# A change to a kernel

A Trainium2 kernel in Tile. Each change is traced through the code before it is run; then its result is given, and at the end why.

## The inputs

From the reference program:

~~~python
D_MODEL = 1024
BATCH = 1
SEQ = 1024
DEPTH = 1
DEC_BATCH = 1
DEC_SEQ = 32
PAST_LEN = 512
CHUNK = 64
D_MIX = D_MODEL
D_CONV = D_MIX // 2
D_RET = D_MIX - D_CONV
N_RET_HEADS = 4
HEAD_DIM = D_RET // N_RET_HEADS
CONV_WIDTH = 31
D_FF = 2816
ROPE_THETA = 10000.0
EPS = 1e-6
D_IN = 2 * D_CONV + 4 * D_RET
kernel_name = "hybrid_conformer_retention_stream_step"
_first_inputs = setup_inputs
_narrow_inputs = setup_inputs
~~~

The reference program's inputs, by name, type and shape:

~~~text
x_prompt: float32 [1, 1024, 1024]
x_sample: float32 [1, 32, 1024]
state_conv: float32 [1, 1, 30, 512]
state_ret: float32 [1, 1, 4, 128, 128]
ffn1_norm_pre: float32 [1, 1024]
ffn1_w_gate: float32 [1, 1024, 2816]
ffn1_w_up: float32 [1, 1024, 2816]
ffn1_w_down: float32 [1, 2816, 1024]
ffn1_norm_post: float32 [1, 1024]
mix_norm_pre: float32 [1, 1024]
w_in: float32 [1, 1024, 3072]
conv_w: float32 [1, 31, 512]
conv_b: float32 [1, 512]
conv_ln_g: float32 [1, 512]
conv_ln_b: float32 [1, 512]
ret_gn_g: float32 [1, 512]
w_out: float32 [1, 1024, 1024]
mix_norm_post: float32 [1, 1024]
ffn2_norm_pre: float32 [1, 1024]
ffn2_w_gate: float32 [1, 1024, 2816]
ffn2_w_up: float32 [1, 1024, 2816]
ffn2_w_down: float32 [1, 2816, 1024]
ffn2_norm_post: float32 [1, 1024]
~~~

## The kernel

This version passes the check below.

~~~python
import heapq
from contextlib import ExitStack
import numpy as np
import concourse.bass as bass
import concourse.tile as tile
from concourse import mybir
from concourse._compat import with_exitstack
F32 = mybir.dt.float32
F32R = mybir.dt.float32r
AF = mybir.ActivationFunctionType
ALU = mybir.AluOpType
P = 128
D = 1024
KD = D // P
FF = 2816
NF = FF // P
TS = 32
TP = 1024
T = TS + TP
PAST = 512
CH = [(0, 416), (416, 384), (800, 256)]
RCH = [[(0, TS), (32, P), (160, P), (288, P)], [(0, P), (128, P), (256, P)], [(0, P), (128, P)]]
GAP = 30
LCH = [(0, 446), (446, 384), (830, 256)]
LGR = [[(0, P), (128, P), (256, P), (384, 62)], RCH[1], RCH[2]]
NCV = 4
CW = 31
H = 4
EPS = 1e-6
GROUPS = [[0, 1, 2], [3, 4, 5], [6, 7, 8], [9, 10, 11], [12, 13, 14], [15, 16, 17], [18, 19], [20, 21]]
GAMMA = [1.0 - 2.0 ** (-5 - h) for h in range(H)]
VEC = {}
_o = 0
for _n, _w in (("f1pre", 8), ("f1post", 8), ("mpre", 8), ("mpost", 8), ("f2pre", 8), ("f2post", 8),
               ("cw", NCV * CW), ("cb", NCV), ("lg", NCV), ("lb", NCV), ("gn", H), ("zc", H), ("ex", H)):
    VEC[_n] = _o
    _o += _w
NVEC = _o
TB = 4
NWL = 7
TAP = 1.5
RT = (2.5, 6.0, 1.0, 4.0)
@with_exitstack
def layer_kernel(ctx: ExitStack, tc: tile.TileContext, a: dict, o: dict):
    nc = tc.nc
    PS = bass.MemoryType.PSUM
    cst = ctx.enter_context(tc.tile_pool(name="cst", bufs=1))
    wsp = ctx.enter_context(tc.tile_pool(name="wsp", bufs=6))
    raw = ctx.enter_context(tc.tile_pool(name="raw", bufs=2))
    yp = ctx.enter_context(tc.tile_pool(name="yp", bufs=1))
    act = ctx.enter_context(tc.tile_pool(name="act", bufs=17))
    tmp = ctx.enter_context(tc.tile_pool(name="tmp", bufs=2))
    sml = ctx.enter_context(tc.tile_pool(name="sml", bufs=2))
    psm = ctx.enter_context(tc.tile_pool(name="psm", bufs=4, space=PS))
    pss = ctx.enter_context(tc.tile_pool(name="pss", bufs=2, space=PS))
    drm = ctx.enter_context(tc.tile_pool(name="drm", bufs=1, space=bass.MemoryType.DRAM))
    vec = cst.tile([P, NVEC], F32, name="vec")
    idn = cst.tile([P, P], F32, name="idn")
    idh = cst.tile([P, P], F32, name="idh")
    one = cst.tile([P, P], F32, name="one")
    mhalf = cst.tile([P, 4], F32, name="mhalf")
    on512 = cst.tile([P, P], F32, name="on512")
    rcol = [cst.tile([P, 4], F32, name=f"rcol{c}") for c in range(len(CH))]
    rbc = [cst.tile([P, n], F32, name=f"rbc{c}") for c, (_, n) in enumerate(CH)]
    uid = [0]
    def nm(s):
        uid[0] += 1
        return f"{s}_{uid[0]}"
    now = [0.0]
    pend = []
    def later(dt, fn):
        uid[0] += 1
        heapq.heappush(pend, (now[0] + dt, uid[0], fn))
    def advance(dt):
        now[0] += dt
        while pend and pend[0][0] <= now[0]:
            heapq.heappop(pend)[2]()
    def step():
        t, _, fn = heapq.heappop(pend)
        now[0] = max(now[0], t)
        fn()
    def flush():
        while pend:
            step()
    def col(name, i):
        return vec[:, VEC[name] + i:VEC[name] + i + 1]
    def weight(src, eng=None):
        r = raw.tile([P, KD, P], F32, name=nm("raw"), tag="raw")
        nc.sync.dma_start(out=r, in_=src.rearrange("p (k c) -> p k c", k=KD))
        hi = wsp.tile([P, KD, P], F32R, name=nm("whi"), tag="wh")
        lo = wsp.tile([P, KD, P], F32R, name=nm("wlo"), tag="wl")
        nc.scalar.activation(hi, r, AF.Copy)
        (eng or nc.gpsimd).tensor_tensor(lo, r, hi, ALU.subtract)
        return hi, lo
    def xtile(c, dt, s):
        return act.tile([P, CH[c][1]], dt, name=nm(s), tag=f"x{c}")
    def ttile(n, s, tag="t"):
        return tmp.tile([P, LCH[0][1]], F32, name=nm(s), tag=tag, bufs=TB if tag == "t" else 1 if tag == "dg" else 2)[:, :n]
    def gemm(ps, wx):
        last = len(wx) - 1
        n = ps.shape[1]
        for i, ((wh, wl), (xh, xl)) in enumerate(wx):
            nc.tensor.matmul(ps, wh, xh, start=i == 0, stop=False)
            nc.tensor.matmul(ps, wh, xl, start=False, stop=False)
            nc.tensor.matmul(ps, wl, xh, start=False, stop=i == last)
            advance(3 * (n / 2400 + 0.0025))
    def ytile(c, k, s):
        return yp.tile([P, CH[c][1]], F32, name=nm(s), tag=f"y{c}_{k}")
    def proj(c, w, xn, s):
        while len(xn[c]) < KD or None in xn[c]:
            step()
        p = mmt(CH[c][1], s)
        gemm(p, [((w[0][:, k], w[1][:, k]), xn[c][k]) for k in range(KD)])
        return p
    def mmt(n, s):
        return psm.tile([P, 512], F32, name=nm(s), tag="mm")[:, :n]
    def stt(n, s, tag="st"):
        return pss.tile([P, 512], F32, name=nm(s), tag=tag)[:, :n]
    def norm(ss, n, groups, inv, ident, done, rpre=None, rout=None, dt=(1.0, 2.5)):
        def first():
            m = len(groups)
            sp = stt(4, "sp")
            for j, (r0, w) in enumerate(groups):
                e = min(r0 + P, n)
                nc.tensor.matmul(sp[:e - r0, j:j + 1], ss[:, r0:e], one[:, 0:1], start=True, stop=True)
            full = [(P, 0, m)] if min(w for _, w in groups[-1:]) == P else [(P, 0, m - 1), (groups[-1][1], m - 1, m)]
            v = sml.tile([P, 4], F32, name=nm("v"), tag="v")
            r = rout if rout is not None else sml.tile([P, 4], F32, name=nm("r"), tag="r")
            for w, j0, j1 in full:
                vv, ss_, rr = v[:w, j0:j1], sp[:w, j0:j1], r[:w, j0:j1]
                if rpre is not None:
                    rp = rpre[:w, j0:j1]
                    t = sml.tile([P, 4], F32, name=nm("v2"), tag="v2")[:w, j0:j1]
                    nc.vector.tensor_tensor(t, ss_, rp, ALU.mult)
                    nc.vector.tensor_tensor(t, t, rp, ALU.mult)
                    ss_ = t
                nc.vector.tensor_scalar(vv, ss_, inv, EPS, ALU.mult, ALU.add)
                nc.gpsimd.tensor_tensor(rr, vv, mhalf[:w, j0:j1], ALU.pow)
                if rpre is not None:
                    nc.vector.tensor_tensor(rr, rr, rp, ALU.mult)
            dg = ttile(n, "dg", "dg")
            runs = []
            for j, (r0, w) in enumerate(groups):
                if runs and runs[-1][2] == w:
                    runs[-1][3] += 1
                else:
                    runs.append([j, r0, w, 1])
            for j, r0, w, k in runs:
                nc.vector.tensor_tensor(
                    dg[:w, r0:r0 + k * w].rearrange("p (j i) -> p j i", j=k),
                    ident[:w, None, :w].to_broadcast([w, k, w]),
                    r[:w, j:j + k, None].to_broadcast([w, k, w]),
                    ALU.mult,
                )
            def second():
                bc = stt(n, "bc", "op")
                for _, r0, w, k in runs:
                    nc.tensor.matmul(bc[:, r0:r0 + k * w], one[:w, :], dg[:w, r0:r0 + k * w], start=True, stop=True)
                done(bc)
            later(dt[1], second)
        later(dt[0], first)
    def square(s, t, n):
        if s is None:
            s = ttile(n, "ss", "ss")
            nc.scalar.activation(s, t, AF.Square)
        else:
            q = ttile(n, "sq")
            nc.scalar.activation(q, t, AF.Square)
            nc.vector.tensor_tensor(s, s, q, ALU.add)
        return s
    def split_x(c, xs, g, k):
        hi = xtile(c, F32R, "xh")
        lo = xtile(c, F32R, "xl")
        nc.scalar.activation(hi, xs, AF.Copy, scale=col(g, k))
        nc.vector.scalar_tensor_tensor(lo, xs, col(g, k), hi, ALU.mult, ALU.subtract)
        return hi, lo
    def pre_norm(c, ss):
        n = CH[c][1]
        norm(ss, n, RCH[c], 1.0 / D, idn, lambda bc: nc.scalar.activation(rbc[c], bc, AF.Copy), rout=rcol[c])
    def load_x(c, src):
        o0, n = CH[c]
        xs = []
        for k in range(KD):
            t = xtile(c, F32, "x")
            nc.sync.dma_start(out=t, in_=src[k, :, o0:o0 + n])
            xs.append(t)
        return xs
    def post_norm(c, ss, ys, xs, g, half, dst, gpre, rpre, nxt):
        o0, n = CH[c]
        def done(bc):
            s2 = None
            for k in range(KD):
                nc.vector.scalar_tensor_tensor(ys[k], ys[k], col(g, k), bc, ALU.mult, ALU.mult)
                (nc.vector if gpre is None and k % 2 else nc.gpsimd).tensor_tensor(xs[k], xs[k], ys[k], ALU.add)
                nc.sync.dma_start(out=dst[k, :, o0:o0 + n], in_=xs[k])
                if gpre:
                    nxt[c].append(split_x(c, xs[k], gpre, k))
                    s2 = square(s2, xs[k], n)
            if gpre:
                pre_norm(c, s2)
        norm(ss, n, RCH[c], 1.0 / D, idh if half else idn, done, rpre=rpre)
    def glu_unit(c, wg, wu, xn, ffp):
        n = CH[c][1]
        pg = proj(c, wg, xn, "pg")
        tg = ttile(n, "tg", "sg")
        nc.vector.tensor_tensor(tg, pg, rbc[c], ALU.mult)
        pu = proj(c, wu, xn, "pu")
        sg = ttile(n, "sg")
        nc.scalar.activation(sg, tg, AF.Silu)
        h32 = ttile(n, "h32")
        nc.vector.tensor_tensor(h32, sg, pu, ALU.mult)
        hi = ffp.tile([P, n], F32R, name=nm("hh"), tag=f"hh{c}")
        lo = ffp.tile([P, n], F32R, name=nm("hl"), tag=f"hl{c}")
        nc.scalar.activation(hi, h32, AF.Copy)
        nc.vector.tensor_tensor(lo, h32, hi, ALU.subtract)
        return hi, lo
    def ffn(xn, wgu, wdn, res, gpost, dst, gpre, ffp):
        ys = [[None] * KD for _ in CH]
        nxt = [[] for _ in CH]
        for gi, grp in enumerate(GROUPS):
            hs = {}
            runs = [grp[:2]] + [[f] for f in grp[2:]] if gi == 0 else [[f] for f in grp]
            for run in runs:
                ws = [(weight(wgu[f, 0]), weight(wgu[f, 1])) for f in run]
                for c in range(len(CH)):
                    for f, (wg, wu) in zip(run, ws):
                        hs[f, c] = glu_unit(c, wg, wu, xn, ffp)
            wd = [weight(wdn[f]) for f in grp]
            last = gi == len(GROUPS) - 1
            if last:
                xs = [load_x(c, res) for c in range(len(CH))]
            for c, (o0, n) in enumerate(CH):
                ss = None
                for k in range(KD):
                    pd = mmt(n, "pd")
                    gemm(pd, [((w[0][:, k], w[1][:, k]), hs[f, c]) for f, w in zip(grp, wd)])
                    if gi == 0:
                        ys[c][k] = ytile(c, k, "y")
                        nc.scalar.activation(ys[c][k], pd, AF.Copy)
                    else:
                        nc.vector.tensor_tensor(ys[c][k], ys[c][k], pd, ALU.add)
                    if last:
                        ss = square(ss, ys[c][k], n)
                if last:
                    post_norm(c, ss, ys[c], xs[c], gpost, True, dst, gpre, rcol[c], nxt)
        return nxt
    def mixer(xn, mx):
        W = CW - 1 + TS + CW - 1 + TP
        msk = mx.tile([P, P], F32, name="msk")
        nc.sync.dma_start(out=msk, in_=a["msk"])
        cos, sin = [], []
        for c, (o0, n) in enumerate(CH):
            for lst, k, x in ((cos, 4, "cos"), (sin, 5, "sin")):
                t = ytile(c, k, x)
                nc.sync.dma_start(out=t, in_=a[x][:, o0:o0 + n])
                lst.append(t)
        rv = mx.tile([P, len(CH), 4, H], F32, name="rv")
        ut = []
        for i in range(NCV):
            u = mx.tile([P, W], F32, name=nm("u"), tag="uc", bufs=5)
            nc.sync.dma_start(out=u[:, 0:CW - 1], in_=a["sconv"][:, i, :])
            nc.gpsimd.memset(u[:, CW - 1 + TS:2 * (CW - 1) + TS], 0.0)
            ut.append(u)
        for i0 in (0, 2):
            pair = [(i, weight(a["wb"][i]), weight(a["wa"][i])) for i in (i0, i0 + 1)]
            for c, (o0, n) in enumerate(CH):
                for i, wb, wa in pair:
                    pb = proj(c, wb, xn, "pb")
                    tb = ttile(n, "tb", "sg")
                    nc.vector.tensor_tensor(tb, pb, rbc[c], ALU.mult)
                    pa = proj(c, wa, xn, "pa")
                    sg = ttile(n, "sgm")
                    nc.scalar.activation(sg, tb, AF.Sigmoid)
                    ta = ttile(n, "ta")
                    nc.vector.tensor_tensor(ta, pa, rbc[c], ALU.mult)
                    u = ut[i]
                    if c == 0:
                        nc.gpsimd.tensor_tensor(u[:, CW - 1:CW - 1 + TS], sg[:, :TS], ta[:, :TS], ALU.mult)
                        nc.gpsimd.tensor_tensor(u[:, 2 * (CW - 1) + TS:2 * (CW - 1) + n], sg[:, TS:], ta[:, TS:], ALU.mult)
                    else:
                        nc.gpsimd.tensor_tensor(u[:, 2 * (CW - 1) + o0:2 * (CW - 1) + o0 + n], sg, ta, ALU.mult)
            if i0 == 0:
                for c, (o0, n) in enumerate(CH):
                    nc.gpsimd.tensor_tensor(cos[c], cos[c], rbc[c], ALU.mult)
                    nc.gpsimd.tensor_tensor(sin[c], sin[c], rbc[c], ALU.mult)
                    for j, (_, L) in enumerate(RCH[c]):
                        nc.vector.tensor_scalar(rv[:L, c, j], vec[:L, VEC["zc"]:VEC["zc"] + H], rcol[c][:L, j:j + 1], None, ALU.mult)
        cv = []
        def conv():
            for i in range(NCV):
                u = ut[i]
                nc.sync.dma_start(out=o["convs"][:, i, :], in_=u[:, TS:TS + CW - 1])
                nc.sync.dma_start(out=o["convp"][:, i, :], in_=u[:, W - (CW - 1):])
                cc = mx.tile([P, W], F32, name=nm("cv"), tag="uc", bufs=5)[:, :W - (CW - 1)]
                w = VEC["cw"] + i * CW
                m = W - (CW - 1)
                nc.vector.tensor_scalar(cc, u[:, 0:m], vec[:, w:w + 1], col("cb", i), ALU.mult, ALU.add)
                yield
                for j in range(1, CW):
                    nc.vector.scalar_tensor_tensor(cc, u[:, j:j + m], vec[:, w + j:w + j + 1], cc, ALU.mult, ALU.add)
                    yield
                cv.append(cc)
        taps = conv()
        def tap():
            if next(taps, 0) is None:
                later(TAP, tap)
        tap()
        r32 = [[None] * len(CH) for _ in range(H)]
        S = {}
        cr = [[None] * KD for _ in CH]
        def retain(h, c, j, r0, L, t):
            smp = L == TS
            o0 = CH[c][0]
            q, k, v = (t[x][:, r0:r0 + L] for x in "qkv")
            def first():
                kp = stt(P, "kp")
                nc.tensor.transpose(kp[:L], k, idn)
                sp = stt(L, "spp")
                nc.tensor.matmul(sp[:L], k, q, start=True, stop=True)
                kt = sml.tile([P, P], F32, name=nm("kt"), tag="kt")
                nc.scalar.activation(kt[:L], kp[:L], AF.Copy, scale=float(GAMMA[h] ** L))
                vp = stt(P, "vp")
                nc.tensor.transpose(vp[:L], v, idn)
                vt = sml.tile([P, P], F32, name=nm("vt"), tag="vt")
                nc.scalar.activation(vt[:L], vp[:L], AF.Copy, scale=rv[:L, c, j, h:h + 1])
                sm = sml.tile([P, P], F32, name=nm("sm"), tag="sm")
                nc.vector.tensor_tensor(sm[:L, :L], sp[:L], msk[:L, :L], ALU.mult)
                later(RT[0], lambda: second(kt, vt, sm))
            def second(kt, vt, sm):
                if smp:
                    R = sml.tile([P, P], F32, name=nm("st0"), tag="st0", bufs=1)
                    nc.sync.dma_start(out=R, in_=a["sret"][:, h, :])
                else:
                    R = S.get(h)
                up = stt(P, "up")
                nc.tensor.matmul(up, kt[:L], vt[:L], start=True, stop=True)
                op = stt(P, "op", "op")
                nc.tensor.matmul(op[:L], sm[:L, :L], vt[:L], start=True, stop=R is None)
                if R is not None:
                    nc.tensor.matmul(op[:L], q, R, start=False, stop=True)
                Sn = sml.tile([P, P], F32, name=nm("S"), tag="S", bufs=3)
                if R is None:
                    nc.scalar.activation(Sn, up, AF.Copy)
                else:
                    nc.vector.scalar_tensor_tensor(Sn, R, float(GAMMA[h] ** L), up, ALU.mult, ALU.add)
                if smp:
                    nc.sync.dma_start(out=o["rets"][:, h, :], in_=Sn)
                else:
                    S[h] = Sn
                    if o0 + r0 + L == T:
                        nc.sync.dma_start(out=o["retp"][:, h, :], in_=Sn)
                bs = sml.tile([P, 6], F32, name=nm("bs"), tag="bs")
                mv = sml.tile([P, 2], F32, name=nm("mv"), tag="mv")
                nc.vector.bn_stats(bs[:L], op[:L])
                nc.vector.bn_aggr(mv[:L], bs[:L])
                rs = sml.tile([P, 2], F32, name=nm("rs"), tag="rs")
                nc.vector.tensor_scalar(rs[:L, 0:1], mv[:L, 1:2], vec[:L, VEC["ex"] + h:VEC["ex"] + h + 1], None, ALU.add)
                nc.gpsimd.tensor_tensor(rs[:L, 1:2], rs[:L, 0:1], mhalf[:L, 0:1], ALU.pow)
                on = sml.tile([P, P], F32, name=nm("on"), tag="on")
                nc.vector.tensor_scalar(on[:L], op[:L], mv[:L, 0:1], rs[:L, 1:2], ALU.subtract, ALU.mult)
                later(RT[1], lambda: third(on))
            def third(on):
                rp = stt(L, "rp")
                nc.tensor.transpose(rp, on[:L], idn[:L, :L])
                if r32[h][c] is None:
                    r32[h][c] = ytile(c, h, "r32")
                r = r32[h][c][:, r0:r0 + L]
                nc.vector.scalar_tensor_tensor(r, rp, col("gn", h), t["g"][:, r0:r0 + L], ALU.mult, ALU.mult)
                if j == len(RCH[c]) - 1 and h == H - 1:
                    for hh in range(H):
                        n = CH[c][1]
                        hi = xtile(c, F32R, "rh")
                        lo = xtile(c, F32R, "rl")
                        nc.scalar.activation(hi, r32[hh][c], AF.Copy)
                        nc.vector.tensor_tensor(lo, r32[hh][c], hi, ALU.subtract)
                        cr[c][NCV + hh] = (hi, lo)
            later(RT[2] + RT[3] * j, first)
        def conv_norm(c):
            l0, n = LCH[c]
            cs = [cv[i][:, l0:l0 + n] for i in range(NCV)]
            s = ttile(n, "cs", "ss")
            nc.gpsimd.tensor_tensor(s, cs[0], cs[1], ALU.add)
            nc.gpsimd.tensor_tensor(s, s, cs[2], ALU.add)
            nc.gpsimd.tensor_tensor(s, s, cs[3], ALU.add)
            def mean():
                mb = stt(n, "mb", "op")
                nc.tensor.matmul(mb, on512, s, start=True, stop=True)
                s2 = None
                for i in range(NCV):
                    nc.vector.tensor_tensor(cs[i], cs[i], mb, ALU.subtract)
                    s2 = square(s2, cs[i], n)
                norm(s2, n, LGR[c], 1.0 / (NCV * P), idn, scale)
            def scale(bc):
                for i in range(NCV):
                    cn = ttile(n, "cn")
                    nc.vector.tensor_tensor(cn, cs[i], bc, ALU.mult)
                    nc.scalar.activation(cn, cn, AF.Silu, scale=col("lg", i), bias=col("lb", i))
                    hi = xtile(c, F32R, "ch")
                    lo = xtile(c, F32R, "cl")
                    for d0, s0, m in ([(0, 0, TS), (TS, TS + GAP, n - TS - GAP)] if c == 0 else [(0, 0, n)]):
                        nc.scalar.activation(hi[:, d0:d0 + m], cn[:, s0:s0 + m], AF.Copy)
                        nc.vector.tensor_tensor(lo[:, d0:d0 + m], cn[:, s0:s0 + m], hi[:, d0:d0 + m], ALU.subtract)
                    cr[c][i] = (hi, lo)
            later(2.5, mean)
        for h in range(H):
            w = {x: weight(a["w" + x][h]) for x in "qkvg"}
            for c, (o0, n) in enumerate(CH):
                ts_ = {}
                for x in "qkvg":
                    p = proj(c, w[x], xn, "p" + x)
                    t = mx.tile([P, CH[0][1]], F32, name=nm(x), tag=x, bufs=2)[:, :n] if x in "qk" else ytile(c, 6 if x == "v" else 7, x)
                    if x in "qk":
                        sw = ttile(n, "sw")
                        nc.scalar.activation(sw[0:64], p[64:128], AF.Copy)
                        nc.scalar.activation(sw[64:128], p[0:64], AF.Copy)
                        nc.vector.tensor_tensor(t, p, cos[c], ALU.mult)
                        nc.gpsimd.tensor_tensor(sw, sw, sin[c], ALU.mult)
                        nc.gpsimd.tensor_tensor(t, t, sw, ALU.add)
                    elif x == "v":
                        nc.scalar.activation(t, p, AF.Copy)
                    else:
                        nc.vector.tensor_tensor(t, p, rbc[c], ALU.mult)
                        nc.scalar.activation(t, t, AF.Silu)
                    ts_[x] = t
                for j, (r0, L) in enumerate(RCH[c]):
                    retain(h, c, j, r0, L, ts_)
                if h == H - 1:
                    for _ in taps:
                        pass
                    conv_norm(c)
        return cr
    def out_proj(cr, res, gpost, dst, gpre):
        nxt = [[] for _ in CH]
        xs = {}
        ys = [[] for _ in CH]
        for cs in ((0, 1), (2,)):
            ss = {c: None for c in cs}
            for k0 in range(0, KD, 2):
                ws = [weight(a["wo"][k]) for k in (k0, k0 + 1)]
                for c in cs:
                    n = CH[c][1]
                    for k, w in enumerate(ws, k0):
                        p = proj(c, w, cr, "po")
                        y = ytile(c, k, "y")
                        nc.scalar.activation(y, p, AF.Copy)
                        ys[c].append(y)
                        ss[c] = square(ss[c], y, n)
            for c in cs:
                xs[c] = load_x(c, res)
                post_norm(c, ss[c], ys[c], xs[c], gpost, False, dst, gpre, None, nxt)
        return nxt
    x1 = drm.tile([KD, P, T], F32, name="x1")
    x2 = drm.tile([KD, P, T], F32, name="x2")
    with tc.manual_schedule(engines={mybir.EngineType.PE}):
        nc.sync.dma_start(out=vec, in_=a["vec"])
        xs = [load_x(c, a["x"]) for c in range(len(CH))]
        nc.sync.dma_start(out=idn, in_=a["idn"])
        nc.vector.memset(one, 1.0)
        nc.vector.memset(mhalf, -0.5)
        nc.vector.memset(on512, 1.0 / (NCV * P))
        nc.vector.tensor_scalar(idh, idn, 0.5, None, ALU.mult)
        xn = [[split_x(c, xs[c][k], "f1pre", k) for k in range(KD)] for c in range(len(CH))]
        for c in range(len(CH)):
            ss = None
            for k in range(KD):
                ss = square(ss, xs[c][k], CH[c][1])
            pre_norm(c, ss)
        with tc.tile_pool(name="ff1", bufs=3) as ffp:
            xn = ffn(xn, a["wgu1"], a["wd1"], a["x"], "f1post", x1, "mpre", ffp)
        with tc.tile_pool(name="mx", bufs=1) as mx:
            xn = out_proj(mixer(xn, mx), x1, "mpost", x2, "f2pre")
        with tc.tile_pool(name="ff2", bufs=3) as ffp:
            ffn(xn, a["wgu2"], a["wd2"], x2, "f2post", o["y"], None, ffp)
            flush()
def constants():
    half = P // 2
    pos = np.concatenate([np.arange(PAST, PAST + TS), np.arange(TP)]).astype(np.float32)
    inv = (np.float64(10000.0) ** (-np.arange(half) / half)).astype(np.float32)
    ang = (pos[None, :] * inv[:, None]).astype(np.float32).astype(np.float64)
    cos, sin = np.cos(ang), np.sin(ang)
    s = P ** -0.5
    g = np.array(GAMMA)
    i = np.arange(P)
    msk = i[None, :] >= i[:, None]
    zc = s * g[None, :] ** (-(i[:, None] + 1.0))
    ex = EPS * g[None, :] ** (-2.0 * (i[:, None] + 1.0))
    f = lambda v: np.ascontiguousarray(v, dtype=np.float32)
    return dict(
        cos=f(np.concatenate([cos, cos])), sin=f(np.concatenate([-sin, sin])),
        msk=f(msk), idn=f(np.eye(P)),
    ), f(np.concatenate([zc, ex], axis=1))
def kernel(**inputs):
    import concourse.bacc as bacc
    from concourse.bass_utils import run_bass_kernel_spmd
    w = {k: np.asarray(v) for k, v in inputs.items()}
    def tiles(m):
        kk, nn = m.shape[0] // P, m.shape[1] // P
        return np.ascontiguousarray(m.reshape(kk, P, nn, P).transpose(2, 1, 0, 3)).reshape(nn, P, kk * P)
    def cols(v):
        return v.reshape(-1, P).T
    arrays, tails = constants()
    x = np.concatenate([w["x_sample"][0], w["x_prompt"][0]], axis=0)
    arrays["x"] = np.ascontiguousarray(x.T).reshape(KD, P, T)
    for i in ("1", "2"):
        arrays["wgu" + i] = np.stack([tiles(w[f"ffn{i}_w_gate"][0]), tiles(w[f"ffn{i}_w_up"][0])], axis=1)
        arrays["wd" + i] = np.ascontiguousarray(w[f"ffn{i}_w_down"][0]).reshape(NF, P, D)
    win = tiles(w["w_in"][0])
    for n, j in (("wa", 0), ("wb", 4), ("wq", 8), ("wk", 12), ("wv", 16), ("wg", 20)):
        arrays[n] = np.ascontiguousarray(win[j:j + 4])
    arrays["wo"] = tiles(w["w_out"][0])
    arrays["sconv"] = np.ascontiguousarray(w["state_conv"][0, 0].T.reshape(NCV, P, CW - 1).transpose(1, 0, 2))
    arrays["sret"] = np.ascontiguousarray(w["state_ret"][0, 0].transpose(1, 0, 2))
    arrays["vec"] = np.ascontiguousarray(np.concatenate(
        [cols(w[n][0]) for n in ("ffn1_norm_pre", "ffn1_norm_post", "mix_norm_pre", "mix_norm_post", "ffn2_norm_pre", "ffn2_norm_post")]
        + [w["conv_w"][0].T.reshape(NCV, P, CW).transpose(1, 0, 2).reshape(P, NCV * CW)]
        + [cols(w[n][0]) for n in ("conv_b", "conv_ln_g", "conv_ln_b", "ret_gn_g")] + [tails], axis=1))
    nc = bacc.Bacc("TRN2", target_bir_lowering=False, num_devices=1, dynamic_dma_scratch_size=1024)
    ins = {k: nc.dram_tensor("in_" + k, v.shape, mybir.dt.from_np(v.dtype), kind="ExternalInput").ap() for k, v in arrays.items()}
    shapes = {"y": (KD, P, T), "convp": (P, NCV, CW - 1), "convs": (P, NCV, CW - 1), "retp": (P, H, P), "rets": (P, H, P)}
    outs = {k: nc.dram_tensor("out_" + k, s, F32, kind="ExternalOutput").ap() for k, s in shapes.items()}
    with tile.TileContext(nc) as tc:
        layer_kernel(tc, ins, outs)
    r = run_bass_kernel_spmd(nc, [{"in_" + k: v for k, v in arrays.items()}], core_ids=[0]).results[0]
    y = r["out_y"].reshape(D, T).T
    conv = lambda v: v.transpose(2, 1, 0).reshape(1, 1, CW - 1, NCV * P)
    ret = lambda v: v.transpose(1, 0, 2)[None, None]
    return (np.ascontiguousarray(y[None, TS:]), np.ascontiguousarray(y[None, :TS]), conv(r["out_convp"]), ret(r["out_retp"]),
            conv(r["out_convs"]), ret(r["out_rets"]))
~~~

## The check

Each version is built for the chip and then run in the instruction-level simulator with its race detector on. The run must end, and the outputs must be finite and agree with the reference within bounds. A version can fail by a data race, a semaphore race, a deadlock, NaN or inf, wrong values, a read of memory that it has not written, or a refusal by the build. The simulator fills memory that was never written with NaN and refuses most reads of bytes that still belong to an earlier tile. Tile gives a tile its slot at its first write; tiles of one tag take their slots in the order in which the code first writes them, while other ready work may be reordered; a deadlock over slots is found when the kernel is built. The race detector takes semaphore waits and drains, with what follows from them, as order. Queue order serves between TensorE's matmuls and transposes, except in the row-tile case below; on another engine it does not order a compute instruction's write after an earlier compute instruction's read, whatever the distance. It also counts as data races, when nothing orders them, two engines on one PSUM bank and 32-partition quadrant, reads included; two matmuls from different row tiles of one tiling mode into one bank and quadrant; and two Pool instructions in which different Q7 cores both read or both write the same 16 partitions, the cores being counted from each operand's start partition. A wait on an engine's compute instruction covers its earlier compute instructions. Most reads of SBUF or PSUM bytes last written under another tensor's name are refused, padding included.

## Change 1, to the kernel above

~~~diff
--- before.py
+++ after.py
@@ -27,7 +27,6 @@
 CW = 31
 H = 4
 EPS = 1e-6
-GROUPS = [[0, 1, 2], [3, 4, 5], [6, 7, 8], [9, 10, 11], [12, 13, 14], [15, 16, 17], [18, 19], [20, 21]]
 GAMMA = [1.0 - 2.0 ** (-5 - h) for h in range(H)]
 VEC = {}
 _o = 0
@@ -39,7 +38,9 @@
 TB = 4
 NWL = 7
 TAP = 1.5
-RT = (2.5, 6.0, 1.0, 4.0)
+RT = (3.0, 8.0, 1.0, 4.0)
+PN = (11.0, 12.0, 9.0)
+GROUPS = [[0, 1], [2, 3], [4, 5, 6], [7, 8, 9], [10, 11, 12], [13, 14, 15], [16, 17, 18], [19, 20, 21]]
 @with_exitstack
 def layer_kernel(ctx: ExitStack, tc: tile.TileContext, a: dict, o: dict):
     nc = tc.nc
@@ -84,25 +85,31 @@
             step()
     def col(name, i):
         return vec[:, VEC[name] + i:VEC[name] + i + 1]
-    def weight(src, eng=None):
+    def weight(src, eng=None, pieces=1):
         r = raw.tile([P, KD, P], F32, name=nm("raw"), tag="raw")
-        nc.sync.dma_start(out=r, in_=src.rearrange("p (k c) -> p k c", k=KD))
         hi = wsp.tile([P, KD, P], F32R, name=nm("whi"), tag="wh")
         lo = wsp.tile([P, KD, P], F32R, name=nm("wlo"), tag="wl")
-        nc.scalar.activation(hi, r, AF.Copy)
-        (eng or nc.gpsimd).tensor_tensor(lo, r, hi, ALU.subtract)
+        s, m = src.rearrange("p (k c) -> p k c", k=KD), KD // pieces
+        def piece(i):
+            e = slice(i * m, (i + 1) * m)
+            nc.sync.dma_start(out=r[:, e], in_=s[:, e])
+            nc.scalar.activation(hi[:, e], r[:, e], AF.Copy)
+            (eng or nc.gpsimd).tensor_tensor(lo[:, e], r[:, e], hi[:, e], ALU.subtract)
+        if pieces > 1:
+            return (hi, lo), piece
+        piece(0)
         return hi, lo
     def xtile(c, dt, s):
         return act.tile([P, CH[c][1]], dt, name=nm(s), tag=f"x{c}")
     def ttile(n, s, tag="t"):
         return tmp.tile([P, LCH[0][1]], F32, name=nm(s), tag=tag, bufs=TB if tag == "t" else 1 if tag == "dg" else 2)[:, :n]
-    def gemm(ps, wx):
+    def gemm(ps, wx, start=True, stop=True):
         last = len(wx) - 1
         n = ps.shape[1]
         for i, ((wh, wl), (xh, xl)) in enumerate(wx):
-            nc.tensor.matmul(ps, wh, xh, start=i == 0, stop=False)
+            nc.tensor.matmul(ps, wh, xh, start=start and i == 0, stop=False)
             nc.tensor.matmul(ps, wh, xl, start=False, stop=False)
-            nc.tensor.matmul(ps, wl, xh, start=False, stop=i == last)
+            nc.tensor.matmul(ps, wl, xh, start=False, stop=stop and i == last)
             advance(3 * (n / 2400 + 0.0025))
     def ytile(c, k, s):
         return yp.tile([P, CH[c][1]], F32, name=nm(s), tag=f"y{c}_{k}")
@@ -159,13 +166,15 @@
                 done(bc)
             later(dt[1], second)
         later(dt[0], first)
-    def square(s, t, n):
+    def square(s, t, n, pool=False):
+        q = ttile(n, "ss", "ss") if s is None else ttile(n, "sq")
+        if pool:
+            nc.gpsimd.tensor_tensor(q, t, t, ALU.mult)
+        else:
+            nc.scalar.activation(q, t, AF.Square)
         if s is None:
-            s = ttile(n, "ss", "ss")
-            nc.scalar.activation(s, t, AF.Square)
+            s = q
         else:
-            q = ttile(n, "sq")
-            nc.scalar.activation(q, t, AF.Square)
             nc.vector.tensor_tensor(s, s, q, ALU.add)
         return s
     def split_x(c, xs, g, k):
@@ -174,14 +183,14 @@
         nc.scalar.activation(hi, xs, AF.Copy, scale=col(g, k))
         nc.vector.scalar_tensor_tensor(lo, xs, col(g, k), hi, ALU.mult, ALU.subtract)
         return hi, lo
-    def pre_norm(c, ss):
+    def pre_norm(c, ss, dt=(1.0, 2.5)):
         n = CH[c][1]
-        norm(ss, n, RCH[c], 1.0 / D, idn, lambda bc: nc.scalar.activation(rbc[c], bc, AF.Copy), rout=rcol[c])
-    def load_x(c, src):
+        norm(ss, n, RCH[c], 1.0 / D, idn, lambda bc: nc.scalar.activation(rbc[c], bc, AF.Copy), rout=rcol[c], dt=dt)
+    def load_x(c, src, ks=range(KD), new=None):
         o0, n = CH[c]
         xs = []
-        for k in range(KD):
-            t = xtile(c, F32, "x")
+        for k in ks:
+            t = new(c, k, "x") if new else xtile(c, F32, "x")
             nc.sync.dma_start(out=t, in_=src[k, :, o0:o0 + n])
             xs.append(t)
         return xs
@@ -197,14 +206,21 @@
                     nxt[c].append(split_x(c, xs[k], gpre, k))
                     s2 = square(s2, xs[k], n)
             if gpre:
-                pre_norm(c, s2)
+                pre_norm(c, s2, (PN[c], 2.5))
         norm(ss, n, RCH[c], 1.0 / D, idh if half else idn, done, rpre=rpre)
-    def glu_unit(c, wg, wu, xn, ffp):
+    def glu_unit(c, wg, wu, xn, ffp, interleave=False):
         n = CH[c][1]
-        pg = proj(c, wg, xn, "pg")
+        if interleave:
+            pg, pu = mmt(n, "pg"), mmt(n, "pu")
+            for k in range(KD):
+                for ps, w in ((pg, wg), (pu, wu)):
+                    gemm(ps, [((w[0][:, k], w[1][:, k]), xn[c][k])], k == 0, k == KD - 1)
+        else:
+            pg = proj(c, wg, xn, "pg")
         tg = ttile(n, "tg", "sg")
         nc.vector.tensor_tensor(tg, pg, rbc[c], ALU.mult)
-        pu = proj(c, wu, xn, "pu")
+        if not interleave:
+            pu = proj(c, wu, xn, "pu")
         sg = ttile(n, "sg")
         nc.scalar.activation(sg, tg, AF.Silu)
         h32 = ttile(n, "h32")
@@ -214,17 +230,18 @@
         nc.scalar.activation(hi, h32, AF.Copy)
         nc.vector.tensor_tensor(lo, h32, hi, ALU.subtract)
         return hi, lo
-    def ffn(xn, wgu, wdn, res, gpost, dst, gpre, ffp):
+    def ffn(xn, wgu, wdn, res, gpost, dst, gpre, ffp, ws=None, order=(0, 1, 2)):
         ys = [[None] * KD for _ in CH]
         nxt = [[] for _ in CH]
         for gi, grp in enumerate(GROUPS):
             hs = {}
             runs = [grp[:2]] + [[f] for f in grp[2:]] if gi == 0 else [[f] for f in grp]
             for run in runs:
-                ws = [(weight(wgu[f, 0]), weight(wgu[f, 1])) for f in run]
-                for c in range(len(CH)):
+                ws = ws or [(weight(wgu[f, 0]), weight(wgu[f, 1])) for f in run]
+                for c in order:
                     for f, (wg, wu) in zip(run, ws):
-                        hs[f, c] = glu_unit(c, wg, wu, xn, ffp)
+                        hs[f, c] = glu_unit(c, wg, wu, xn, ffp, c == order[0] and f == run[0] and order[0] != 0)
+                ws, order = None, range(len(CH))
             wd = [weight(wdn[f]) for f in grp]
             last = gi == len(GROUPS) - 1
             if last:
@@ -453,20 +470,35 @@
     x2 = drm.tile([KD, P, T], F32, name="x2")
     with tc.manual_schedule(engines={mybir.EngineType.PE}):
         nc.sync.dma_start(out=vec, in_=a["vec"])
-        xs = [load_x(c, a["x"]) for c in range(len(CH))]
-        nc.sync.dma_start(out=idn, in_=a["idn"])
         nc.vector.memset(one, 1.0)
         nc.vector.memset(mhalf, -0.5)
         nc.vector.memset(on512, 1.0 / (NCV * P))
+        xn = [None] * len(CH)
+        first = [weight(a["wgu1"][0, 0], pieces=2), weight(a["wgu1"][0, 1], nc.vector, 2)]
+        c = 2
+        xs, xn[c] = [], []
+        for i in range(2):
+            for _, piece in first:
+                piece(i)
+            ks = range(i * KD // 2, (i + 1) * KD // 2)
+            xs += load_x(c, a["x"], ks, ytile)
+            xn[c] += [split_x(c, xs[k], "f1pre", k) for k in ks]
+        nc.sync.dma_start(out=idn, in_=a["idn"])
         nc.vector.tensor_scalar(idh, idn, 0.5, None, ALU.mult)
-        xn = [[split_x(c, xs[c][k], "f1pre", k) for k in range(KD)] for c in range(len(CH))]
-        for c in range(len(CH)):
+        ws = [tuple(w for w, _ in first), (weight(a["wgu1"][1, 0]), weight(a["wgu1"][1, 1]))]
+        ss = None
+        for k in range(KD):
+            ss = square(ss, xs[k], CH[c][1])
+        pre_norm(c, ss, (7.5, 2.0))
+        for c, dt in ((0, 16.0), (1, 30.0)):
+            xs = load_x(c, a["x"], new=ytile)
+            xn[c] = [split_x(c, xs[k], "f1pre", k) for k in range(KD)]
             ss = None
             for k in range(KD):
-                ss = square(ss, xs[c][k], CH[c][1])
-            pre_norm(c, ss)
+                ss = square(ss, xs[k], CH[c][1])
+            pre_norm(c, ss, (dt, 2.0))
         with tc.tile_pool(name="ff1", bufs=3) as ffp:
-            xn = ffn(xn, a["wgu1"], a["wd1"], a["x"], "f1post", x1, "mpre", ffp)
+            xn = ffn(xn, a["wgu1"], a["wd1"], a["x"], "f1post", x1, "mpre", ffp, ws, (2, 0, 1))
         with tc.tile_pool(name="mx", bufs=1) as mx:
             xn = out_proj(mixer(xn, mx), x1, "mpost", x2, "f2pre")
         with tc.tile_pool(name="ff2", bufs=3) as ffp:
~~~

### Trace

1. The diff in order.
   - `GROUPS` moves and is regrouped with two pairs first. `RT[0]`, `RT[1]` grow to 3.0 and 8.0, and `PN` is new.
   - `weight` gains `pieces`, which touches tags `raw` (2), `wh` (6) and `wl` (6).
   - `gemm` gains `start`/`stop`. The PSUM banks of tag `mm` are involved.
   - `square` gains a Pool form and one path for `q`, on tags `ss` and `t`.
   - `pre_norm` takes `dt`, `load_x` takes `ks` and `new`, and `post_norm` passes `PN[c]`.
   - `glu_unit` gains `interleave`, with two `mm` tiles open together.
   - `ffn` takes `ws` and `order`.
   - The prologue loads x into `y{c}_{k}`, starts with chunk 2 and gives `pre_norm` delays of 7.5, 16.0 and 30.0.

2. `GROUPS`: [0,1], [2,3], then six threes give 4 + 18 = 22 = `NF`. Every index 0..21 occurs once. In group 0, `runs = [grp[:2]] + []` is [[0,1]], which matches the two pairs in `ws`. The ff pool has `bufs=3` per tag, and at most three `hh{c}` tiles per group are needed. This closes.

3. `weight` with pieces: m = 8/2 = 4, so the slices are 0:4 and 4:8. Both are written by piece(0) and piece(1) for both weights in the prologue loop before any matmul is traced. The two raw tiles take both `raw` slots. The next two weights wait until the second pieces have been read, and those pieces are traced earlier and depend on no matmul. `wh` holds 2 + 2, and the group 0 down weights make 6 of 6. The second weight's subtraction runs on `nc.vector`, with SBUF operands all starting at partition 0. This closes.

4. Interleave and PSUM: do two open groups destroy each other? `pg, pu = mmt(n, "pg"), mmt(n, "pu")` are two [P, 512] fp32 tiles of 2 KiB per partition, so each has its own bank. `gemm(..., k == 0, k == KD - 1)` starts each group once and stops it once. The Trainium skill's PSUM page limits the clearing by a first matmul to its own bank and the quadrants it writes, so pg survives the start of pu. The bank count stays 4 `mm` + 2 `st` + 2 `op` = 8. This closes.

5. `square`: no printed caller passes `pool=True`, so ScalarE still squares. For `s is None`, `q` has tag `ss`, as in the old code. This closes.

6. x in y tiles: `ytile(c, k, "x")` uses tag `y{c}_{k}` with one slot. Its readers are `split_x` and `square`, both traced in the prologue. The next user of the slot is `ys[c][k] = ytile(c, k, "y")` in group 0, after them. Tag `x{c}` now holds 16 of 17. `idn` is loaded before `idh` is computed and before any `norm` closure runs. This closes.

7. The delays remain. `rbc[c]` is written only by the closure `lambda bc: nc.scalar.activation(rbc[c], bc, AF.Copy)`, called from `second`. That is traced when `advance` or `step` reaches its time. Question: is it traced before `nc.vector.tensor_tensor(tg, pg, rbc[c], ALU.mult)`? Tile takes dependencies from the traced order, so a read traced first gets no dependency on a later write.

   Chunk 2, f = 0: no gemm runs in the prologue, so `now` = 0. `pre_norm(c, ss, (7.5, 2.0))` queues `first` at 7.5. The other two are queued at 16.0 and 30.0.
   - Each interleaved gemm has one pair and n = 256, so it advances 3 × (256/2400 + 0.0025) = 0.3275.
   - First trip: pg gives 0.3275 and pu gives 0.655. A middle trip, k = 3: 8 × 0.3275 = 2.62. Last trip: 16 × 0.3275 = 5.24.
   - 5.24 < 7.5, so `first` for chunk 2 has not run, nor has `second`.

   The next traced line is the read of `rbc[2]`. No `step` comes between: the interleave branch does not call `proj`, and the loop inside `proj` waits only on `xn`, which is full.

8. Could another line write `rbc[2]` earlier? The names `rbc` and `rcol` come from `cst.tile`, which writes nothing. The prologue memsets are on `one`, `mhalf` and `on512`. No earlier pass through the layer exists. The suspicion stands: the VectorE multiply reads a tile that has had no write.

9. Does the second unit recover? For f = 1 on chunk 2, pg by `proj` runs 8 × 0.3275 = 2.62, so `now` = 7.86. `first` runs on the last of those gemms and queues `second` at 9.86. The read of `rbc[2]` follows at 7.86, again before the write. `second` runs during pu, at about 10.15.

   Chunk 0: `now` starts at 10.48. With n = 416 each gemm adds 3 × (416/2400 + 0.0025) = 0.5275, and eight add 4.22, to 14.70. `first` is due at 16.0, so `rbc[0]` is read unwritten as well.

   Chunk 1: four chunk 0 projections end at 10.48 + 16.88 = 27.36. Eight gemms of 0.4875 end at 31.26. `first` runs just after 30.0 and `second` needs 2.0 more, which lies past 31.26. `rbc[1]` is read unwritten too.

   The constant of the passing code agrees with this reading: with delays 1.0 and 2.5, `first` ran by 1.055 and `second` by about 3.69, before the chunk 0 read at 4.22.

10. `PN`: the last group has three members. Chunk 0's `post_norm` is called at T0. Its `done` runs near T0 + 3.5, the statistics near T0 + 14.5 and `rbc[0]` near T0 + 17. Chunks 1 and 2 of the down projection add 11.7 + 7.86 = 19.56, so the mixer begins after that. Chunk 1's `rbc` comes near T0 + 29.7, against a chunk 1 start near T0 + 36.4. Chunk 2's comes near T0 + 34.6, against about T0 + 52. This closes.

11. `RT` only moves the retention closures. Their effect on the order of `S` and the `st` slots comes long after the first fault, so it is not pursued.

12. Weighing: the unwritten read of `rbc[2]` in the first gated unit follows from trace-time arithmetic and does not depend on the schedule. It comes before any output. Memory never written holds NaN, and the tile has no earlier write for Tile to depend on, so refusal of the read is the expected first sign, with NaN or a builder complaint as lesser possibilities. The forecast is a read of memory that was never written.

Verdict before the run: it reads memory that it has not written, or goes out of bounds (chance of passing: 4 in 100).

### Result

The version read memory that it had not written, or went out of bounds.

~~~text
RuntimeError: Attempt to read data for sbuf tensor rbc2_95 (id: 17) accessed memory that's uninitialized
~~~

## Trying a fix

Steps 7 and 9 found this fault: the refused tensor rbc2_95 is `rbc[2]`, read at 5.24 before its write. The sibling reads of `rbc[0]` at 14.70 and `rbc[1]` at 31.26 have the same slip. Shorter delays must trace each `second` before its read while keeping the early chunk 2 start.

~~~diff
--- before.py
+++ after.py
@@ -490,6 +490,6 @@
         for k in range(KD):
             ss = square(ss, xs[k], CH[c][1])
-        pre_norm(c, ss, (7.5, 2.0))
-        for c, dt in ((0, 16.0), (1, 30.0)):
+        pre_norm(c, ss, (2.5, 2.0))
+        for c, dt in ((0, 11.0), (1, 27.0)):
             xs = load_x(c, a["x"], new=ytile)
             xn[c] = [split_x(c, xs[k], "f1pre", k) for k in range(KD)]
~~~

Chunk 2: `first` runs at 2.62 and `second` at 4.9125, before 5.24. Chunk 0: 11.0075 and 13.1175, before 14.70. Chunk 1: near 27.36 and 29.80, before 31.26. The third `ss` tile waits only for chunk 2's statistics matmul, which needs nothing later, so no slot cycle is expected. The single `dg` slot is used in turn. The main risk is a hidden fault in the longer `PN` or `RT` delays. Chance of passing: 77 in 100.

The patched version passed the check.

The run confirms that the shorter delays put the write before the refused read and that the forecast's feared fault in `PN` or `RT` did not show; no run tested the two changed lines apart, and nothing was run on a chip. This cures the fault. It gives up the later statistics matmuls at 7.5, 16.0 and 30.0, and order still rests on tuned constants. Another place is before the multiply in `glu_unit`: call `step()` until `rbc[c]` is written.

## Why change 1 failed

The rule comes from the trace's account of Tile and from the check: emission order decides dependencies, and a VectorE instruction such as this multiply may not read unwritten bytes.

The same read stands in the passing kernel. There delays 1.0 and 2.5 put the write of `rbc[0]` at 3.6925, before the first read at 4.22.

A chip would be harmed too (not run): the code makes VectorE multiply by whatever SBUF held.

The trace in hindsight. Step 7 decided it, and step 8 closed the one escape.

Step 9 has three false numbers. "`first` runs on the last of those gemms": 5.24 + 7 × 0.3275 = 7.5325 already passes 7.5, so it runs on the seventh of eight. "queues `second` at 9.86": it is 7.5325 + 2.0 = 9.5325. "at about 10.15": `second` runs at 7.86 + 6 × 0.3275 = 9.825. The read at 7.86 still comes first.

The early reads of `rbc[0]` and `rbc[1]` recount correctly, but the failing run stopped before them. The patched version moves those writes ahead of their reads too. The doubt in step 12 between refusal and NaN is settled as refusal.

To carry over. When a change retunes trace-time delays of deferred closures, or moves the reads of what they write, add up the `advance` amounts to each first read of what a closure writes, and confirm that the write is emitted earlier.
